# A change to a kernel

A Trainium2 kernel in raw Bass. Each change is traced through the code before it is run; then its result is given, and at the end why.

## The inputs

From the reference program:

~~~python
D_MODEL = 1024
BATCH = 1
SEQ = 512
DEPTH = 2
CHUNK = 64
N_A = DEPTH // 2
N_B = DEPTH - N_A
CONV_WIDTH = 3
N_HEADS = 16
HEAD_DIM = D_MODEL // N_HEADS
D_FF = -(-8 * D_MODEL // (3 * 256)) * 256
Q_BLOCK = 128
N_MOD = 6
LN_EPS = 1e-5
DEEPNORM_ALPHA = (2.0 * DEPTH) ** 0.25
DEEPNORM_BETA = (8.0 * DEPTH) ** -0.25
DEPTH_2 = 1
MLA_HEADS = 4
QK_NOPE = 128
QK_ROPE = 64
V_HEAD = 128
Q_LORA = 256
KV_LORA = 256
QK_HEAD = QK_NOPE + QK_ROPE
MLA_WIDTH = MLA_HEADS * V_HEAD
HG_HEADS = 4
HG_DK = 128
HG_DV = 128
HG_FDIM = HG_HEADS * HG_DK
HG_WIDTH = HG_HEADS * HG_DV
D_MIX = MLA_WIDTH + HG_WIDTH
D_FF_2 = -(-8 * D_MODEL // (3 * 256)) * 256
PLE_DIM = 256
ROPE_THETA = 10000.0
EPS = 1e-6
IN_SIZES = (Q_LORA, KV_LORA, QK_ROPE, HG_FDIM, HG_FDIM, HG_FDIM, HG_WIDTH, HG_WIDTH)
D_IN = sum(IN_SIZES)
IN_SPLITS = tuple(int(v) for v in np.cumsum(IN_SIZES)[:-1])
_drawn_inputs = setup_inputs
def setup_inputs(seed=0):
    out = dict(first_inputs(seed))
    for name, value in second_inputs(seed + 1).items():
        if name != "x":
            out[name + "_2"] = value
    return out
def setup_inputs(seed=0):
    import zlib
    import numpy as np
    out = dict(_drawn_inputs(seed))
    spreads = {}
    factors = {'b_ada': 3.555,
     'b_ada_kv': 8.0,
     'w_k': 3.313,
     'w_f': 8.0,
     'b_f': 4.729,
     'attn_w_q': 3.316,
     'g_qa_2': 8.0,
     'g_kva_2': 8.0,
     'g_qn_2': 8.0,
     'g_kn_2': 8.0,
     'lb_param_2': 64.0,
     'g_ple_2': 200.0,
     'g_hgo_2': 8.0,
     'g_ffn_2': 7.414,
     'p_2': 3.195,
     'w_ple_gate_2': 4.554,
     'w_ple_proj_2': 3.2}
    for name, (base, spread) in spreads.items():
        noise = np.random.default_rng([zlib.crc32(name.encode()), seed]).standard_normal(out[name].shape)
        drawn = base * np.exp(spread * noise) if base else spread * noise
        out[name] = __import__('jax').numpy.asarray(drawn.astype(out[name].dtype))
    for name, factor in factors.items():
        out[name] = (out[name] * factor).astype(out[name].dtype)
    return out
~~~

## The kernel

This version passes the check below. Parts that the changes do not touch are left out, as marked.

~~~python
from contextlib import ExitStack
import numpy as np
import concourse.bass as bass
from concourse import mybir
F32 = mybir.dt.float32
F32R = mybir.dt.float32r
I32 = mybir.dt.int32
ALU = mybir.AluOpType
ACT = mybir.ActivationFunctionType
AX = mybir.AxisListType
P = 128
S = 512
D = 1024
DT = D // P
TT = S // P
F = 2816
FT = F // P
FFN_PARTS = ((0, 12), (12, 10))
ALPHA = 4.0 ** 0.25
LN_EPS, RMS_EPS = 1e-5, 1e-6
FOX_HEADS, FOX_DIM = 16, 64
MLA_HEADS, NOPE, ROPE, VH = 4, 128, 64, 128
QK_HEAD = NOPE + ROPE
HG_HEADS, CHUNK = 4, 64
NCH = S // CHUNK
MASKED = -1e30
COL = 256
SLOT = 2048
GS = 1024
C_IDENT, C_ONES, C_MEAN, C_MASK, C_TRIF, C_TRIB, C_ROT, C_RESET, C_FREQ = 0, 128, 256, 384, 512, 576, 640, 704, 1216
C_COLS = 1217
# ... lines 32 to 58 left out
class Queue:
    def __init__(self, sem):
        self.sem, self.items, self.count = sem, [], 0
    def do(self, emit, *after):
        self.count += 1
        self.items.append((emit, list(flat(after)), self.sem, 1))
        return (self.sem, self.count)
    def quiet(self, emit, *after):
        self.items.append((emit, list(flat(after)), None, 0))
    def dma(self, out, in_, sem, *after):
        self.items.append((lambda e: e.dma_start(out, in_), list(flat(after)), sem, 16))
    def wait(self, *after):
        self.items.append((None, list(flat(after)), None, 0))
    def play(self, engine):
        seen = {}
        for emit, after, sem, by in self.items:
# ... lines 75 to 81 left out
            if emit is not None:
                ins = emit(engine)
                if by:
                    ins.then_inc(sem, by)
class TensorQueue(Queue):
    def mm(self, out, w, x, start, stop, *after, signal=False, shared=False):
        put = self.do if signal else self.quiet
        return put(lambda e: e.matmul(out, w, x, start=start, stop=stop, skip_group_check=shared), *after)
    def turn(self, out, x, ident, *after, signal=False):
        put = self.do if signal else self.quiet
        return put(lambda e: e.transpose(out, x, ident), *after)
class VecQueue(Queue):
    def tt(self, out, a, b, op, *after):
        return self.do(lambda e: e.tensor_tensor(out, a, b, op), *after)
    def ts(self, out, a, s1, op0, s2, op1, *after):
        if op1 is None:
            return self.do(lambda e: e.tensor_scalar(out, a, s1, None, op0), *after)
        return self.do(lambda e: e.tensor_scalar(out, a, s1, s2, op0, op1), *after)
    def stt(self, out, a, s, b, op0, op1, *after):
        return self.do(lambda e: e.scalar_tensor_tensor(out=out, in0=a, scalar=s, in1=b, op0=op0, op1=op1), *after)
# ... lines 102 to 107 stand in the diff
    def __init__(self, ap, home=None, start=0):
        self.ap, self.home, self.start, self.ready, self.free = ap, home, start, [], []
    @property
    def old(self):
        return self.ready + self.free
    def wrote(self, *marks):
        self.ready, self.free = list(marks), []
    def read(self, *marks):
        self.free += marks
class Ring:
    def __init__(self, bufs):
        self.bufs, self.n = bufs, 0
    def next(self):
        self.n += 1
        return self.bufs[(self.n - 1) % len(self.bufs)]
class Chunk:
    pass
def view(bufs, n, width):
    a = bufs[0].start
    return bufs[0].home[:, a:a + n * width].rearrange("p (n w) -> p n w", n=n)
def wide(ap):
    return ap.unsqueeze(2).to_broadcast((P, NCH, CHUNK))
def take_over(new, old):
    for a, b in zip(new, old):
        a.ready, a.free = [], list(b.old)
def program(nc, t, out):
    with ExitStack() as ctx:
        sem = lambda name: ctx.enter_context(nc.semaphore(name))
        pe, act = TensorQueue(sem("pe_done")), ActQueue(sem("act_done"))
        dve, pool = VecQueue(sem("dve_done")), VecQueue(sem("pool_done"))
        sp = Queue(None)
        place = [(nc.sbuf_base + 63) // 64 * 64]
        def at(name, cols, dt, offset=None):
            if offset is None:
                offset = place[0]
                place[0] += (cols * 4 + 63) // 64 * 64
            h = nc.alloc_sbuf_tensor_at(name, [P, cols], dt, offset=offset)
            return h, offset
# ... lines 146 to 150 left out
        X = tiles(at("stream", DT * S, F32)[0], DT)
        oh, off = at("operand_hi", DT * S, F32R)
        ol, off2 = at("operand_lo", DT * S, F32R)
        H_hi, H_lo = tiles(oh, DT), tiles(ol, DT)
        A = tiles(at("operand_scratch", 2 * DT * S, F32, off)[0], 2 * DT)
        gh, off = at("hidden_hi", 12 * S, F32R)
        gl, off2 = at("hidden_lo", 12 * S, F32R)
        G_hi, G_lo = tiles(gh, 12), tiles(gl, 12)
        G = tiles(at("hidden_scratch", 24 * S, F32, off)[0], 24)
        eh, off = at("scratch", 22 * S, F32)
        E = tiles(eh, 22)
        m_raw = [Buf(at(f"mod_raw{i}", 2 * GS, F32, off + i * 2 * GS * 4)[0]) for i in range(2)]
        m_acc = [Buf(at(f"mod_acc{i}", GS, F32, off + (4 + i) * GS * 4)[0]) for i in range(2)]
        cst = at("constants", C_COLS, F32)[0]
        vecs = at("vectors", 256, F32)[0]
        mods = at("modulations", 14 * DT, F32)[0]
# ... lines 167 to 173 stand in the diff
        fgate_hi = at("forget_w_hi", DT * FOX_HEADS, F32R)[0]
        fgate_lo = at("forget_w_lo", DT * FOX_HEADS, F32R)[0]
        B = [Buf(ctx.enter_context(nc.psum_tensor(f"bank{i}", [P, S], F32))) for i in range(8)]
        ident, ones, mean_w = (cst[:, c:c + P] for c in (C_IDENT, C_ONES, C_MEAN))
        ones_col = cst[:, C_ONES:C_ONES + 1]
        s_small, s_x, s_pos, s_p, s_wf, s_out = (sem(n) for n in ("s_small", "s_x", "s_pos", "s_p", "s_wf", "s_out"))
# ... lines 180 to 185 left out
        COLUMN = {}
        def rows(table, names):
            r = 0
            for name in names:
                src = t[name]
# ... lines 191 to 216 left out
        def vcol(name, i=0, n=1, rows=P):
            c = COLUMN[name] + i
            return vecs[0:rows, c:c + n]
# ... lines 220 to 223 left out
        class Modulation:
            def __init__(self):
                self.loaded, self.step_n, self.pending = 0, 0, None
                self.sems = [sem("mod_load0"), sem("mod_load1")]
                self.ready = {}
                self.vec_ready = None
            def load(self):
# ... lines 231 to 238 left out
                sp.dma(b.ap[:, :].rearrange("p (k n) -> p k n", k=2), src, self.sems[g % 2], b.old)
# ... lines 240 to 282 left out
        def plain(w, k0, kt, c0, nc_):
            src = w.rearrange("(k p) n -> p k n", p=P)[:, k0:k0 + kt, c0:c0 + nc_]
# ... lines 285 to 306 left out
        plan_full("fox_v", t["w_v"], span(0, D))
        plan_full("fox_o", t["attn_w_o"][0], span(0, D))
        plan_ffn("ffn1", t["ffn_w_gate"][1], t["ffn_w_up"][1], t["ffn_w_down"][1])
        w_in = t["w_in_2"][0]
        Z0 = 576
# ... lines 312 to 319 stand in the diff
            ((lambda r, k=k: r[:, k * 1024:(k + 1) * 1024].rearrange("p (h n) -> p h n", h=MLA_HEADS)[:, :, 0:QK_HEAD]),
             wqb[k]) for k in range(2)]))
        plan.append(("mla_kv",) + plain(t["w_kvb_2"][0], 0, 2, 0, 1024))
        plan_full("mix_o", t["w_o_2"][0], span(0, D))
        plan_ffn("ffn2", t["w_gate_2"][0], t["w_up_2"][0], t["w_down_2"][0])
        plan.append(("ple_proj",) + plain(t["w_ple_proj_2"][0], 0, 2, 0, 1024))
        plan_full("ple_gate", t["w_ple_gate_2"][0], span(0, D))
        class Weights:
            def __init__(self):
                self.sems = [sem(f"w_load{i}") for i in range(3)]
# ... lines 330 to 332 left out
            def load(self, j):
# ... lines 334 to 336 left out
                for dst, src in plan[j][3]:
                    sp.dma(dst(w_raw[s]), src, self.sems[s], self.raw_used.get(j - 3))
                    self.total[s] += 16
                self.raw_ready[j] = (self.sems[s], self.total[s])
            def cut(self, j):
                if j >= len(plan) or j in self.split:
                    return
                n = plan[j][1] * plan[j][2]
                raw, hi, lo = w_raw[j % 3][:, 0:n], w_hi[j % 2][:, 0:n], w_lo[j % 2][:, 0:n]
                before = self.used.get(j - 2)
                m_hi = act.act(hi, raw, ACT.Copy, self.raw_ready[j], before)
# ... lines 348 to 354 stand in the diff
                self.load(i)
                self.cut(i)
# ... lines 357 to 363 stand in the diff
                ck.hi = w_hi[i % 2][:, 0:kt * cols_].rearrange("p (k n) -> p k n", k=kt)
                ck.lo = w_lo[i % 2][:, 0:kt * cols_].rearrange("p (k n) -> p k n", k=kt)
                ck.kt, ck.ready, ck.i = kt, self.split[i], i
                return ck
            def done(self, ck, mark):
                self.used[ck.i] = mark
        wts = Weights()
        lin = Ring(B[0:4])
        def product(name, hi, lo, ntiles, banks=None, start=True, stop=True, ck=None):
            ck = ck or wts.take(name)
            banks = banks or [lin.next() for _ in range(ntiles)]
            for k in range(ck.kt):
                for n, b in enumerate(banks):
                    wh, wl = (w[:, k, n * P:(n + 1) * P] for w in (ck.hi, ck.lo))
                    first = start and k == 0
                    last = k == ck.kt - 1
                    pe.mm(b.ap[:, :], wh, hi[k].ap, first, False, ck.ready, hi[k].ready, b.old if first else None)
                    pe.mm(b.ap[:, :], wl, hi[k].ap, False, False)
                    m = pe.mm(b.ap[:, :], wh, lo[k].ap, False, stop and last, lo[k].ready,
                              signal=last)
                    if last and stop:
                        b.wrote(m)
            for k in range(ck.kt):
                hi[k].read(m)
# ... lines 388 to 398 stand in the diff
                    pe.mm(b.ap[:, 0:n], xh, pick(ck.hi, k), k == 0, False, ck.ready, hi[k].ready, b.old if k == 0 else None)
                    pe.mm(b.ap[:, 0:n], xh, pick(ck.lo, k), False, False)
                    m = pe.mm(b.ap[:, 0:n], xl, pick(ck.hi, k), False, last, lo[k].ready, signal=last)
                b.wrote(m)
                store(i, b)
            for k in range(ck.kt):
                hi[k].read(m)
                lo[k].read(m)
            wts.done(ck, m)
        def split_tile(full, hi, lo, rows=slice(0, P), low=pool):
            m1 = act.act(hi.ap[rows, :], full.ap[rows, :], ACT.Copy, full.ready, hi.old)
            m2 = low.tt(lo.ap[rows, :], full.ap[rows, :], hi.ap[rows, :].bitcast(F32), ALU.subtract,
                        full.ready, m1, lo.old)
            full.read(m1, m2)
            hi.wrote(m1)
# ... lines 414 to 445 stand in the diff
            for d in range(DT):
                a, b = scale[:, d:d + 1], shift[:, d:d + 1]
                full = full_ring.next()
                m0 = pool.ts(full.ap, X[d].ap, a, ALU.mult, b, ALU.add, X[d].ready, full.old, ready)
                full.wrote(m0)
                m1 = act.act(H_hi[d].ap, X[d].ap, ACT.Identity, X[d].ready, ready, H_hi[d].old, scale=a, bias=b)
                m2 = dve.tt(H_lo[d].ap, full.ap, H_hi[d].ap.bitcast(F32), ALU.subtract, m0, m1, H_lo[d].old)
# ... lines 453 to 510 left out
        def residual(name, hi, lo, gate, gate_ready, after_tile, kparts=1):
            for j in range(DT // 2):
                banks = None
                for h in range(kparts):
                    ck = wts.take(name)
                    banks = product(None, hi[h * ck.kt:], lo[h * ck.kt:], 2, banks, h == 0, h == kparts - 1, ck=ck)
                for n, b in enumerate(banks):
                    d = 2 * j + n
                    if gate is None:
                        m = dve.tt(X[d].ap, b.ap[:, :], X[d].ap, ALU.add, b.ready, X[d].old)
                    else:
                        m = dve.stt(X[d].ap, b.ap[:, :], gate[:, d:d + 1], X[d].ap, ALU.mult, ALU.add,
                                    b.ready, X[d].old, gate_ready)
                    b.read(m)
                    X[d].wrote(m)
                    after_tile(d)
# ... lines 527 to 565 left out
        for b in G_hi + G_lo:
            b.free += [(pe.sem, pe.count)]
# ... lines 568 to 638 left out
            def keep(i, b, j=j):
                m = act.act(v_nat[:, i, j * COL:(j + 1) * COL], b.ap[:, 0:COL], ACT.Copy, b.ready, d_v.old)
                b.read(m)
                v_marks.append(m)
# ... lines 643 to 652 left out
        m1 = act.act(wf_hi, wf_ap, ACT.Copy, (s_wf, 16))
        m2 = dve.tt(wf_lo, wf_ap, wf_hi.bitcast(F32), ALU.subtract, (s_wf, 16), m1)
# ... lines 655 to 678 left out
        m1 = act.act(fe.ap[R, :], fz.ap[R, :], ACT.Abs, m, fe.old)
        m1 = act.act(fe.ap[R, :], fe.ap[R, :], ACT.Exp, m1, scale=-1.0)
        m1 = dve.ts(fe.ap[R, :], fe.ap[R, :], 1.0, ALU.add, None, None, m1)
        m1 = act.act(fe.ap[R, :], fe.ap[R, :], ACT.Ln, m1)
# ... lines 683 to 694 left out
        sc_ring = Ring([B[0], B[1]])
        t_banks = [B[2], B[3], B[4], B[5]]
# ... lines 697 to 777 left out
        o_old, d_soft = {}, [Buf(None), Buf(None)]
# ... lines 779 to 787 left out
        for b in G_hi + G_lo:
            b.free += [(pe.sem, pe.count)]
# ... lines 790 to 818 left out
        RR = slice(0, ROPE)
        rope_cos, rope_sin = E[18], E[19]
# ... lines 821 to 836 left out
        m1 = act.act(rope_sin.ap[RR, :], ang.ap[RR, :], ACT.Sin, m, rope_sin.old)
        m = act.act(turns.ap[RR, :], ang.ap[RR, :], ACT.Abs, m)
        m = dve.ts(turns.ap[RR, :], turns.ap[RR, :], -1.0, ALU.mult, float(np.pi / 2), ALU.add, m)
        m2 = act.act(rope_cos.ap[RR, :], turns.ap[RR, :], ACT.Sin, m, rope_cos.old)
# ... lines 841 to 844 left out
        c0 = COLUMN["lb_param_2"]
# ... lines 846 to 849 left out
        m1 = dve.tt(e1, l1, lmax, ALU.subtract, m)
        m0 = act.act(e0, e0, ACT.Exp, m0)
        m1 = act.act(e1, e1, ACT.Exp, m1)
# ... lines 853 to 857 left out
        hq, ff, fb_, hg = G[4:8], G[8:12], G[16:20], G[20:24]
        hv, lat, kr = E[0:4], E[4:8], E[8]
        v2 = view(hv, TT, S)
        def keep_all(name, bufs, func, then=None):
            for j in range(len(bufs) // 2):
                for n, b in enumerate(product(name, H_hi, H_lo, 2)):
                    o = bufs[2 * j + n]
                    m = act.act(o.ap, b.ap[:, :], func, b.ready, o.old)
                    o.wrote(m)
                    b.read(m)
                    if then:
                        then(2 * j + n, o)
# ... lines 870 to 876 left out
        for j in range(2):
            def keep_v(i, b, j=j):
                m = act.act(v2[:, i, j * COL:(j + 1) * COL], b.ap[:, 0:COL], ACT.Copy, b.ready, [x.old for x in hv])
                b.read(m)
                hv_marks.append(m)
            product_tokens("z_v", H_hi, H_lo, keep_v)
        def gate_of(direction):
            def then(h, o):
                i = direction * HG_HEADS + h
# ... lines 886 to 1048 stand in the diff
            m = pool.ts(kk.ap, f.ap, -1.0, ALU.mult, 1.0, ALU.add, f.ready, kk.old)
            kk.wrote(m)
            m1 = act.act(lf.ap, f.ap, ACT.Ln, f.ready, lf.old)
            lf.wrote(m1)
            f.read(m, m1)
            m = dve.do(lambda e: e.tensor_tensor_scan(bs.ap, cst[:, C_RESET:C_RESET + S], lf.ap, 0.0, ALU.mult, ALU.add),
# ... lines 1055 to 1058 left out
                m = dve.tt(ch(bs.ap), ch(lf.ap), wide(decay[:, 8:16]), ALU.add, m0)
            lf.wrote(m)
            bs.wrote(m)
            last = CHUNK - 1 if fwd else 0
            mid = CHUNK // 2 - 1 if fwd else CHUNK // 2
            at_last, at_mid = wide(ch(bs.ap)[:, :, last]), wide(ch(bs.ap)[:, :, mid])
# ... lines 1065 to 1072 stand in the diff
            q = hq[h]
            m = dve.tt(eq.ap, eq.ap, q.ap, ALU.mult, m2, q.ready)
            eq.wrote(m)
            q.read(m)
            m = dve.tt(ek.ap, ek.ap, kk.ap, ALU.mult, m1, kk.ready)
            ek.wrote(m)
            kk.read(m)
            m = pool.tt(eb.ap, eb.ap, q.ap, ALU.mult, m4, q.ready)
            eb.wrote(m)
            q.read(m)
# ... lines 1083 to 1090 stand in the diff
                m = pe.mm(b.ap[r, o], ek.ap[:, c], eq.ap[:, c], True, True, ek.ready, eq.ready, b.old, signal=(n == NCH - 1))
            b.wrote(m)
            ek.read(m)
            eq.read(m)
            tri = cst[:, (C_TRIF if fwd else C_TRIB):(C_TRIF if fwd else C_TRIB) + CHUNK]
            for half in range(2):
                r = slice(half * CHUNK, (half + 1) * CHUNK)
                m = dve.tt(am.ap[r, :].rearrange("p (i c) -> p i c", i=TT)[:, :, half * CHUNK:(half + 1) * CHUNK],
                           b.ap[r, 0:TT * CHUNK].rearrange("p (i c) -> p i c", i=TT),
# ... lines 1100 to 1106 stand in the diff
            b.wrote(m)
            el.read(m)
            m = act.act(kt_.ap, b.ap[:, :], ACT.Copy, b.ready, kt_.old)
# ... lines 1110 to 1116 stand in the diff
                          signal=(n >= NCH - 2))
# ... lines 1118 to 1137 stand in the diff
            for i in range(TT):
                c = slice(i * P, (i + 1) * P)
                pe.mm(outs.ap[:, c], v2[:, i, h * P:(h + 1) * P], am.ap[:, c], True, False, am.ready, hv_marks,
                      outs.old if i == 0 else None, shared=True)
                before = [n for n in (2 * i, 2 * i + 1) if n in state]
                for n in before:
                    c = slice(n * CHUNK, (n + 1) * CHUNK)
                    m = pe.mm(outs.ap[:, c], where(n), eb.ap[:, c], False, n == before[-1], state[n], eb.ready,
                              signal=True, shared=True)
# ... lines 1147 to 1177 stand in the diff
            b.free += [(pe.sem, pe.count), (dve.sem, dve.count), (act.sem, act.count), (pool.sem, pool.count)]
        ffn("ffn2", None, None, square_tile)
        rms_operand(vcol("g_ple_2", 0, DT))
        p_nat = view(E, TT, 2 * P)
        e_old = [b.old for b in E[0:2]]
        sp.dma(p_nat, t["p_2"].rearrange("l a (i p) d -> p (l a i) d", p=P), s_p, e_old)
        for k in range(2):
            b = B[6]
            for i in range(TT):
                m = pe.turn(b.ap[:, i * P:(i + 1) * P], p_nat[:, i, k * P:(k + 1) * P], ident, (s_p, 16), b.old,
                            signal=(i == TT - 1))
            b.wrote(m)
            full = full_ring.next()
# ... lines 1191 to 1194 left out
        E[0].free += [(pe.sem, pe.count)]
        E[1].free += [(pe.sem, pe.count)]
        proj = E[2:10]
        ck = wts.take("ple_proj")
        for d in range(DT):
            b = lin.next()
            c = slice(d * P, (d + 1) * P)
            for k in range(2):
                pe.mm(b.ap[:, :], ck.hi[:, k, c], G_hi[k].ap, k == 0, False, ck.ready, G_hi[k].ready, b.old)
                pe.mm(b.ap[:, :], ck.lo[:, k, c], G_hi[k].ap, False, False)
                mq = pe.mm(b.ap[:, :], ck.hi[:, k, c], G_lo[k].ap, False, k == 1, G_lo[k].ready, signal=(k == 1))
# ... lines 1206 to 1224 left out
        for i in range(TT):
            for half in range(2):
                b = turn_ring.next()
                for n in range(4):
                    d = 4 * half + n
                    m = pe.turn(b.ap[:, n * P:(n + 1) * P], X[d].ap[:, i * P:(i + 1) * P], ident, X[d].ready, b.old,
                                signal=(n == 3))
# ... lines 1232 to 1275 left out
~~~

## The check

Each version is built for the chip and then run in the instruction-level simulator with its race detector on. The run must end, and the outputs must be finite and agree with the reference within bounds. A version can fail by a data race, a semaphore race, a deadlock, NaN or inf, wrong values, a read of memory that it has not written, or a refusal by the build. The simulator fills memory that was never written with NaN and refuses most reads of bytes that still belong to an earlier tile.

## Change 1, to the kernel above

~~~diff
--- before.py
+++ after.py
@@ -102,6 +102,8 @@
     def copy(self, out, a, *after):
         return self.do(lambda e: e.tensor_copy(out, a), *after)
 class ActQueue(Queue):
+    def preload(self, name):
+        self.quiet(lambda e: e.preload_act_table_set(name))
     def act(self, out, a, func, *after, scale=1.0, bias=0.0, accum=None):
         return self.do(lambda e: e.activation(out, a, func, bias=bias, scale=scale, accum_out=accum), *after)
 class Buf:
@@ -167,7 +169,7 @@
         cols = at("columns", 256, F32)[0]
         c_act = at("c_act", 8, F32)[0]
         diag = at("diagonals", TT * P, F32)[0]
-        stat = at("stats", 64, F32)[0]
+        stat = at("stats", 128, F32)[0]
         sel = at("selectors", P, F32)[0]
         lows = at("lower_bounds", 64, F32)[0]
         decay = at("decay", 16, F32)[0]
@@ -312,8 +314,8 @@
         plan_full("z_cq", w_in, [0])
         plan_full("z_ckv", w_in, [256])
         plan_full("z_kr", w_in, [512], P)
-        for name, c0 in (("z_v", Z0 + 3 * 512), ("z_ff", Z0 + 512), ("z_fb", Z0 + 2 * 512),
-                         ("z_q", Z0), ("z_g", Z0 + 4 * 512)):
+        for name, c0 in (("z_v", Z0 + 3 * 512), ("z_q", Z0), ("z_g", Z0 + 4 * 512),
+                         ("z_ff", Z0 + 512), ("z_fb", Z0 + 2 * 512)):
             plan_full(name, w_in, span(c0, 512))
         wqb = t["w_qb_2"][0].rearrange("(k p) (h n) -> k p h n", p=P, h=MLA_HEADS)
         plan.append(("mla_q", 2, 1024, [
@@ -348,7 +350,7 @@
                 m_lo = dve.tt(lo, raw, hi.bitcast(F32), ALU.subtract, self.raw_ready[j], m_hi, before)
                 self.raw_used[j] = [m_hi, m_lo]
                 self.split[j] = [m_hi, m_lo]
-            def take(self, name):
+            def take(self, name, ahead=True):
                 i = self.n
                 self.n += 1
                 assert plan[i][0] == name, (plan[i][0], name)
@@ -357,7 +359,8 @@
                 self.load(i + 1)
                 self.load(i + 2)
                 self.load(i + 3)
-                self.cut(i + 1)
+                if ahead:
+                    self.cut(i + 1)
                 mod.step()
                 _, kt, cols_, _ = plan[i]
                 ck = Chunk()
@@ -388,11 +391,12 @@
                 lo[k].read(m)
             wts.done(ck, m)
             return banks
-        def product_tokens(name, hi, lo, store, ck=None, pick=None, n=COL):
+        def product_tokens(name, hi, lo, store, ck=None, pick=None, n=COL, ring=None):
             ck = ck or wts.take(name)
+            ring = ring or lin
             pick = pick or (lambda w, k: w[:, k, :])
             for i in range(TT):
-                b = lin.next()
+                b = ring.next()
                 for k in range(ck.kt):
                     xh, xl = hi[k].ap[:, i * P:(i + 1) * P], lo[k].ap[:, i * P:(i + 1) * P]
                     last = k == ck.kt - 1
@@ -414,32 +418,48 @@
             hi.read(m2)
             lo.wrote(m2)
         sq_ring = Ring(E[20:22])
-        def add_squares(ap, rows, ready, first, last):
+        def add_squares(ap, rows, ready, first, last, bank=None, c0=0, clear=True):
+            bank = bank or B[5]
             sq = sq_ring.next()
             m = act.act(sq.ap[0:rows, :], ap, ACT.Square, ready, sq.old)
             sq.wrote(m)
             for i in range(TT):
-                m2 = pe.mm(B[5].ap[:, i:i + 1], sq.ap[0:rows, i * P:(i + 1) * P], cst[0:rows, C_ONES:C_ONES + 1],
-                           first and i == 0, last, sq.ready, B[5].old if first and i == 0 else None,
+                start = first and i == 0 and clear
+                m2 = pe.mm(bank.ap[:, c0 + i:c0 + i + 1], sq.ap[0:rows, i * P:(i + 1) * P],
+                           cst[0:rows, C_ONES:C_ONES + 1], start, last, sq.ready, bank.old if start else None,
                            signal=(i == TT - 1), shared=True)
             sq.read(m2)
             if last:
-                B[5].wrote(m2)
+                bank.wrote(m2)
             return m
-        def inverse_root(n, eps):
-            m = dve.ts(stat[:, 0:TT], B[5].ap[:, 0:TT], 1.0 / n, ALU.mult, eps, ALU.add, B[5].ready, d_stat.old)
-            B[5].read(m)
-            m = act.act(stat[:, 4:4 + TT], stat[:, 0:TT], ACT.Sqrt, m)
-            m = dve.do(lambda e: e.reciprocal(stat[:, 8:8 + TT], stat[:, 4:4 + TT]), m)
+        def root_log(v, r, w, m):
+            m = act.act(r, v, ACT.Ln, m)
+            m = act.act(r, r, ACT.Exp, m, scale=-0.5)
+            m1 = dve.tt(w, r, r, ALU.mult, m)
+            m1 = dve.tt(w, w, v, ALU.mult, m1)
+            m1 = dve.ts(w, w, -0.5, ALU.mult, 1.5, ALU.add, m1)
+            return dve.tt(r, r, w, ALU.mult, m1)
+        def spread(r, bank, ready):
             for i in range(TT):
-                m1 = dve.ts(diag[:, i * P:(i + 1) * P], ident, stat[:, 8 + i:9 + i], ALU.mult, None, None, m, d_diag.old)
-            d_stat.wrote(m1)
+                m1 = dve.ts(diag[:, i * P:(i + 1) * P], ident, r[:, i:i + 1], ALU.mult, None, None, ready, d_diag.old)
             d_diag.wrote(m1)
             for i in range(TT):
-                m = pe.mm(B[4].ap[:, i * P:(i + 1) * P], ones, diag[:, i * P:(i + 1) * P], True, True,
-                          m1, B[4].old, signal=(i == TT - 1))
+                m = pe.mm(bank.ap[:, i * P:(i + 1) * P], ones, diag[:, i * P:(i + 1) * P], True, True,
+                          m1, bank.old, signal=(i == TT - 1))
             d_diag.read(m)
-            B[4].wrote(m)
+            bank.wrote(m)
+            return m1
+        def inverse_root(n, eps, sums=None, bank=None, log=False):
+            sums, bank = sums or B[5], bank or B[4]
+            v, r, w = (stat[:, 4 * i:4 * i + TT] for i in range(3))
+            m = dve.ts(v, sums.ap[:, 0:TT], 1.0 / n, ALU.mult, eps, ALU.add, sums.ready, d_stat.old)
+            sums.read(m)
+            if log:
+                m = root_log(v, r, w, m)
+            else:
+                m = act.act(r, v, ACT.Sqrt, m)
+                m = dve.do(lambda e: e.reciprocal(r, r), m)
+            d_stat.wrote(spread(r, bank, m))
         d_stat, d_diag = Buf(None), Buf(None)
         full_ring = Ring(E[13:16])
         def operand(scale, shift, ready):
@@ -886,163 +906,163 @@
                 m = pool.ts(o.ap, o.ap, oml[:, i:i + 1], ALU.mult, low[:, i:i + 1], ALU.add, o.ready, low_ready)
                 o.wrote(m)
             return then
+        keep_all("z_q", hq, ACT.Silu)
+        keep_all("z_g", hg, ACT.Silu)
         keep_all("z_ff", ff, ACT.Sigmoid, gate_of(0))
         keep_all("z_fb", fb_, ACT.Sigmoid, gate_of(1))
-        keep_all("z_q", hq, ACT.Silu)
-        keep_all("z_g", hg, ACT.Silu)
         for b, m in zip(hv, [hv_marks] * 4):
             b.wrote(*m)
         take_over(A, H_hi + H_lo)
         for b in A:
             b.free += [(pe.sem, pe.count)]
+        take_over(H_hi[0:4] + H_lo[0:4], A[0:4] + A[8:12])
         lat_hi = [Buf(G_hi[k].ap) for k in range(4)]
         lat_lo = [Buf(G_lo[k].ap) for k in range(4)]
         take_over(lat_hi, G[0:4])
         take_over(lat_lo, G[12:16])
-        for half, gain in ((0, "g_qa_2"), (1, "g_kva_2")):
-            for k in range(2):
-                x = lat[2 * half + k]
-                x.read(add_squares(x.ap, P, x.ready, k == 0, k == 1))
-            inverse_root(2 * P, RMS_EPS)
-            for k in range(2):
-                x, full = lat[2 * half + k], full_ring.next()
-                m = dve.stt(full.ap, x.ap, vcol(gain, k), B[4].ap[:, :], ALU.mult, ALU.mult, x.ready, B[4].ready, full.old)
-                full.wrote(m)
-                x.read(m)
-                B[4].read(m)
-                split_tile(full, lat_hi[2 * half + k], lat_lo[2 * half + k])
-        qn, qr, kn, mv = A[4:8], A[12:16], lat, E[9:13]
-        ck = wts.take("mla_q")
-        for h in range(MLA_HEADS):
-            for part, (dst, rows_) in enumerate(((qn[h], P), (qr[h], ROPE))):
-                b = lin.next()
-                c = slice(h * COL + part * P, h * COL + part * P + P)
+        act.preload("natural_log_exp_and_others")
+        def latent_attention():
+            sums, wide_bank, two = B[2], B[3], Ring(B[0:2])
+            qn_ring, P_ring, PT = Ring([E[4], E[6]]), Ring([E[13], E[14]]), A[4:8]
+            kn, qr, vh, rk = E[11], E[9], E[12], E[15]
+            rot_tmp = rk
+            pt = view(PT, TT, S)
+            for half, gain in ((0, "g_qa_2"), (1, "g_kva_2")):
                 for k in range(2):
-                    pe.mm(b.ap[:, :], ck.hi[:, k, c], lat_hi[k].ap, k == 0, False, ck.ready, lat_hi[k].ready, b.old)
-                    pe.mm(b.ap[:, :], ck.lo[:, k, c], lat_hi[k].ap, False, False)
-                    mq = pe.mm(b.ap[:, :], ck.hi[:, k, c], lat_lo[k].ap, False, k == 1, lat_lo[k].ready, signal=(k == 1))
-                b.wrote(mq)
-                m = act.act(dst.ap[0:rows_, :], b.ap[0:rows_, :], ACT.Copy, b.ready, dst.old)
-                b.read(m)
+                    x = lat[2 * half + k]
+                    x.read(add_squares(x.ap, P, x.ready, k == 0, k == 1, sums))
+                inverse_root(2 * P, RMS_EPS, sums, wide_bank, log=True)
+                for k in range(2):
+                    x, full = lat[2 * half + k], lat[2 * half + k]
+                    m = dve.stt(full.ap, x.ap, vcol(gain, k), wide_bank.ap[:, :], ALU.mult, ALU.mult,
+                                x.old, wide_bank.ready)
+                    full.wrote(m)
+                    wide_bank.read(m)
+                    split_tile(full, lat_hi[2 * half + k], lat_lo[2 * half + k])
+                yield
+            def rotate(x, dst):
+                m = pe.mm(wide_bank.ap[RR, :], cst[RR, C_ROT:C_ROT + ROPE], x.ap[RR, :], True, True, x.ready,
+                          wide_bank.old, signal=True)
+                wide_bank.wrote(m)
+                y = rot_tmp
+                m = dve.tt(y.ap[RR, :], wide_bank.ap[RR, :], rope_sin.ap[RR, :], ALU.mult, wide_bank.ready,
+                           rope_sin.ready, y.old)
+                y.wrote(m)
+                wide_bank.read(m)
+                m = dve.tt(dst.ap[RR, :], x.ap[RR, :], rope_cos.ap[RR, :], ALU.mult, x.old, rope_cos.ready, dst.old)
+                rope_cos.read(m)
+                m = dve.tt(dst.ap[RR, :], dst.ap[RR, :], y.ap[RR, :], ALU.add, m, y.ready)
+                rope_sin.read(m)
+                y.read(m)
                 dst.wrote(m)
-        wts.done(ck, mq)
-        ck = wts.take("mla_kv")
-        for h in range(MLA_HEADS):
-            b = lin.next()
-            c = slice(h * COL, h * COL + P)
-            for k in range(2):
-                pe.mm(b.ap[:, :], ck.hi[:, k, c], lat_hi[2 + k].ap, k == 0, False, ck.ready, lat_hi[2 + k].ready, b.old)
-                pe.mm(b.ap[:, :], ck.lo[:, k, c], lat_hi[2 + k].ap, False, False)
-                m = pe.mm(b.ap[:, :], ck.hi[:, k, c], lat_lo[2 + k].ap, False, k == 1, lat_lo[2 + k].ready, signal=(k == 1))
-            b.wrote(m)
-            m = act.act(kn[h].ap, b.ap[:, :], ACT.Copy, b.ready, kn[h].old)
-            b.read(m)
-            kn[h].wrote(m)
-        mv_ap = view(mv, TT, S)
-        mv_marks = []
-        def keep_mv(i, b):
-            m = act.act(mv_ap[:, i, :], b.ap[:, :], ACT.Copy, b.ready, mv[i].old)
-            b.read(m)
-            mv[i].wrote(m)
-            mv_marks.append(m)
-        product_tokens(None, lat_hi[2:4], lat_lo[2:4], keep_mv, ck=ck, n=S,
-                       pick=lambda w, k: w[:, k, :].rearrange("p (h n) -> p h n", h=MLA_HEADS)[:, :, P:COL])
-        take_over(G[0:4], lat_hi)
-        take_over(G[12:16], lat_lo)
-        for b in G[0:4] + G[12:16]:
-            b.free += [(pe.sem, pe.count), (pool.sem, pool.count)]
-        tmp = Ring(G[0:4])
-        def rotate(x, dst):
-            m = pe.mm(B[6].ap[RR, :], cst[RR, C_ROT:C_ROT + ROPE], x.ap[RR, :], True, True, x.ready, B[6].old, signal=True)
-            B[6].wrote(m)
-            y = tmp.next()
-            m = dve.tt(y.ap[RR, :], B[6].ap[RR, :], rope_sin.ap[RR, :], ALU.mult, B[6].ready, rope_sin.ready, y.old)
-            y.wrote(m)
-            B[6].read(m)
-            m = dve.tt(dst.ap[RR, :], x.ap[RR, :], rope_cos.ap[RR, :], ALU.mult, x.old, rope_cos.ready, dst.old)
-            rope_cos.read(m)
-            m = dve.tt(dst.ap[RR, :], dst.ap[RR, :], y.ap[RR, :], ALU.add, m, y.ready)
-            y.read(m)
-            dst.wrote(m)
-        kg = E[13]
-        m = dve.ts(kg.ap[RR, :], kr.ap[RR, :], vcol("g_kn_2", 1, rows=ROPE), ALU.mult, None, None, kr.ready, kg.old)
-        kg.wrote(m)
-        rotate(kg, kg)
-        krh = [Buf(G[12 + h].ap) for h in range(MLA_HEADS)]
-        take_over(krh, G[12:16])
-        for h in range(MLA_HEADS):
-            for nope, ropep, gain, is_q in ((qn[h], qr[h], "g_qn_2", True), (kn[h], kr, "g_kn_2", False)):
-                nope.read(add_squares(nope.ap, P, nope.ready, True, False))
-                ropep.read(add_squares(ropep.ap[RR, :], ROPE, ropep.ready, False, True))
-                inverse_root(QK_HEAD, RMS_EPS)
-                m = dve.stt(nope.ap, nope.ap, vcol(gain), B[4].ap[:, :], ALU.mult, ALU.mult, nope.old, B[4].ready)
-                nope.wrote(m)
-                if is_q:
-                    m = dve.stt(ropep.ap[RR, :], ropep.ap[RR, :], vcol(gain, 1, rows=ROPE), B[4].ap[RR, :], ALU.mult,
-                                ALU.mult, ropep.old, B[4].ready)
-                    ropep.wrote(m)
-                    B[4].read(m)
-                    rotate(ropep, ropep)
-                else:
-                    m = dve.tt(krh[h].ap[RR, :], kg.ap[RR, :], B[4].ap[RR, :], ALU.mult, kg.ready, B[4].ready, krh[h].old)
-                    krh[h].wrote(m)
-                    kg.read(m)
-                    B[4].read(m)
-        pr4, pt4 = E[13:17], G[0:4]
-        for h in range(MLA_HEADS):
-            mx, rs = stat[:, 16:20], stat[:, 20:24]
-            for i in range(TT):
-                b = sc_ring.next()
-                q = slice(i * P, (i + 1) * P)
-                pe.mm(b.ap[:, :], qn[h].ap[:, q], kn[h].ap, True, False, qn[h].ready, kn[h].ready, b.old)
-                m = pe.mm(b.ap[:, :], qr[h].ap[RR, q], krh[h].ap[RR, :], False, True, qr[h].ready, krh[h].ready, signal=True)
+            kr.read(add_squares(kr.ap[RR, :], ROPE, kr.ready, True, True, sums))
+            m_kr = dve.copy(stat[:, 96:96 + TT], sums.ap[:, 0:TT], sums.ready)
+            sums.read(m_kr)
+            m = dve.ts(kr.ap[RR, :], kr.ap[RR, :], vcol("g_kn_2", 1, rows=ROPE), ALU.mult, None, None, kr.old)
+            kr.wrote(m)
+            rotate(kr, kr)
+            yield
+            ckq = wts.take("mla_q", ahead=False)
+            ckv = wts.take("mla_kv", ahead=False)
+            def project(ck, c, x0, b):
+                for k in range(2):
+                    xh, xl = lat_hi[x0 + k], lat_lo[x0 + k]
+                    pe.mm(b.ap[:, :], ck.hi[:, k, c], xh.ap, k == 0, False, ck.ready, xh.ready, b.old)
+                    pe.mm(b.ap[:, :], ck.lo[:, k, c], xh.ap, False, False)
+                    m = pe.mm(b.ap[:, :], ck.hi[:, k, c], xl.ap, False, k == 1, xl.ready, signal=(k == 1))
                 b.wrote(m)
-                qn[h].read(m)
-                qr[h].read(m)
-                kn[h].read(m)
-                krh[h].read(m)
-                m = dve.do(lambda e, b=b, i=i: e.reduce_max(mx[:, i:i + 1], b.ap[:, :], AX.X), b.ready, d_soft[0].old)
-                m = dve.ts(mx[:, i:i + 1], mx[:, i:i + 1], -(QK_HEAD ** -0.5), ALU.mult, None, None, m)
-                m = act.act(pr4[i].ap, b.ap[:, :], ACT.Exp, m, b.ready, pr4[i].old, bias=mx[:, i:i + 1],
-                            scale=QK_HEAD ** -0.5, accum=rs[:, i:i + 1])
-                b.read(m)
-                m = dve.do(lambda e, i=i: e.reciprocal(rs[:, i:i + 1], rs[:, i:i + 1]), m)
-                m = dve.ts(pr4[i].ap, pr4[i].ap, rs[:, i:i + 1], ALU.mult, None, None, m)
-                pr4[i].wrote(m)
-            d_soft[0].wrote(m)
-            for j in range(TT):
-                b = t_banks[j]
+                return m
+            for h in range(MLA_HEADS):
+                qn = qn_ring.next()
+                for part, (dst, rows_, src, x0, gain, gi) in enumerate((
+                        (qn, P, ckq, 0, "g_qn_2", 0), (qr, ROPE, ckq, 0, "g_qn_2", 1), (kn, P, ckv, 2, "g_kn_2", 0))):
+                    b = two.next()
+                    m_ck = project(src, slice(h * COL + (P if part == 1 else 0), h * COL + (P if part == 1 else 0) + P), x0, b)
+                    m1 = add_squares(b.ap[0:rows_, :], rows_, b.ready, part != 1, part != 0, sums,
+                                     c0=(TT if part == 2 else 0), clear=(part == 0))
+                    m2 = dve.ts(dst.ap[0:rows_, :], b.ap[0:rows_, :], vcol(gain, gi, rows=rows_), ALU.mult, None, None,
+                                b.ready, dst.old)
+                    b.read(m1, m2)
+                    dst.wrote(m2)
+                wts.used[ckq.i] = m_ck
+                def keep(i, b):
+                    m = act.act(vh.ap[:, i * P:(i + 1) * P], b.ap[:, 0:P], ACT.Copy, b.ready, vh_old)
+                    b.read(m)
+                    marks.append(m)
+                vh_old, marks = vh.old, []
+                product_tokens(None, lat_hi[2:4], lat_lo[2:4], keep, ck=ckv, n=P, ring=two,
+                               pick=lambda w, k: w[:, k, h * COL + P:(h + 1) * COL])
+                vh.wrote(*marks)
+                yield
+                v8, r8, w8, rq, mx, rs = (stat[:, c:c + n] for c, n in ((48, 8), (56, 8), (64, 8), (72, 8), (80, 4), (84, 4)))
+                m = dve.tt(w8[:, TT:2 * TT], sums.ap[:, TT:2 * TT], stat[:, 96:96 + TT], ALU.add, sums.ready, d_mla.old, m_kr)
+                m1 = dve.ts(v8[:, 0:TT], sums.ap[:, 0:TT], 1.0 / QK_HEAD, ALU.mult, RMS_EPS, ALU.add, sums.ready, d_mla.old)
+                sums.read(m, m1)
+                m = dve.ts(v8[:, TT:2 * TT], w8[:, TT:2 * TT], 1.0 / QK_HEAD, ALU.mult, RMS_EPS, ALU.add, m)
+                m = root_log(v8, r8, w8, [m, m1])
+                m_rq = dve.ts(rq[:, 0:TT], r8[:, 0:TT], QK_HEAD ** -0.5, ALU.mult, None, None, m)
+                m_rn = dve.ts(rq[:, TT:2 * TT], r8[:, 0:TT], -QK_HEAD ** -0.5, ALU.mult, None, None, m)
+                rotate(qr, qr)
+                spread(r8[:, TT:2 * TT], wide_bank, m)
+                m = act.act(rk.ap, wide_bank.ap[:, :], ACT.Copy, wide_bank.ready, rk.old)
+                wide_bank.read(m)
+                rk.wrote(m)
+                yield
                 for i in range(TT):
-                    m = pe.turn(b.ap[:, i * P:(i + 1) * P], pr4[i].ap[:, j * P:(j + 1) * P], ident, pr4[i].ready, b.old,
-                                signal=True)
-                    pr4[i].read(m)
-                b.wrote(m)
-                if j % 2 == 0:
-                    m = act.act(pt4[j].ap, b.ap[:, :], ACT.Copy, b.ready, pt4[j].old)
-                else:
-                    m = dve.copy(pt4[j].ap, b.ap[:, :], b.ready, pt4[j].old)
-                b.read(m)
-                pt4[j].wrote(m)
-            for j in range(TT):
-                m = pe.mm(B[6].ap[:, :], mv_ap[:, j, h * P:(h + 1) * P], pt4[j].ap, j == 0, j == TT - 1,
-                          pt4[j].ready, mv_marks, B[6].old, signal=True)
-                pt4[j].read(m)
-            B[6].wrote(m)
-            if h == 0:
-                take_over(H_hi[0:4] + H_lo[0:4], A[0:4] + A[8:12])
-            m1 = act.act(H_hi[h].ap, B[6].ap[:, :], ACT.Copy, B[6].ready, H_hi[h].old)
-            m2 = dve.tt(H_lo[h].ap, B[6].ap[:, :], H_hi[h].ap.bitcast(F32), ALU.subtract, B[6].ready, m1, H_lo[h].old)
-            B[6].read(m1, m2)
-            H_hi[h].wrote(m1)
-            H_hi[h].read(m2)
-            H_lo[h].wrote(m2)
-        for b in mv:
-            b.free += [(pe.sem, pe.count)]
-        take_over(H_hi[4:8] + H_lo[4:8], A[4:8] + A[12:16])
-        take_over(G[12:16], krh)
+                    b, pr = two.next(), P_ring.next()
+                    q = slice(i * P, (i + 1) * P)
+                    pe.mm(b.ap[:, :], qn.ap[:, q], kn.ap, True, False, qn.ready, kn.ready, b.old)
+                    m = pe.mm(b.ap[:, :], qr.ap[RR, q], kr.ap[RR, :], False, True, qr.ready, kr.ready, signal=True)
+                    b.wrote(m)
+                    for x in (qn, qr, kn, kr):
+                        x.read(m)
+                    m = dve.do(lambda e, b=b, i=i, pr=pr: e.tensor_tensor_reduce(
+                        pr.ap, b.ap[:, :], rk.ap, 1.0, -3.0e38, ALU.mult, ALU.max, mx[:, i:i + 1]),
+                        b.ready, rk.ready, pr.old, d_mla.old)
+                    b.read(m)
+                    rk.read(m)
+                    m = dve.tt(mx[:, i:i + 1], mx[:, i:i + 1], rq[:, TT + i:TT + i + 1], ALU.mult, m, m_rn)
+                    m = act.act(pr.ap, pr.ap, ACT.Exp, m, m_rq, bias=mx[:, i:i + 1], scale=rq[:, i:i + 1],
+                                accum=rs[:, i:i + 1])
+                    m_e = m
+                    m = dve.do(lambda e, i=i: e.reciprocal(rs[:, i:i + 1], rs[:, i:i + 1]), m)
+                    m = pool.ts(pr.ap, pr.ap, rs[:, i:i + 1], ALU.mult, None, None, m)
+                    pr.wrote(m)
+                    m_last = m
+                    if i % 2 == 1:
+                        yield
+                    for j in range(TT):
+                        m = pe.turn(sums.ap[:, j * P:(j + 1) * P], pr.ap[:, j * P:(j + 1) * P], ident, pr.ready,
+                                    sums.old, signal=(j == TT - 1))
+                    pr.read(m)
+                    sums.wrote(m)
+                    m = act.act(pt[:, :, q], sums.ap[:, :].rearrange("p (j n) -> p j n", j=TT), ACT.Copy, sums.ready,
+                                [x.old for x in PT] if i == 0 else None)
+                    sums.read(m)
+                d_mla.wrote(m_last)
+                for x in PT:
+                    x.wrote(m)
+                for j in range(TT):
+                    m = pe.mm(wide_bank.ap[:, :], vh.ap[:, j * P:(j + 1) * P], PT[j].ap, j == 0, j == TT - 1,
+                              PT[j].ready, vh.ready, wide_bank.old if j == 0 else None, signal=True)
+                    PT[j].read(m)
+                vh.read(m)
+                wide_bank.wrote(m)
+                m1 = act.act(H_hi[h].ap, wide_bank.ap[:, :], ACT.Copy, wide_bank.ready, H_hi[h].old)
+                m2 = dve.tt(H_lo[h].ap, wide_bank.ap[:, :], H_hi[h].ap.bitcast(F32), ALU.subtract, wide_bank.ready, m1,
+                            H_lo[h].old)
+                wide_bank.read(m1, m2)
+                H_hi[h].wrote(m1)
+                H_hi[h].read(m2)
+                H_lo[h].wrote(m2)
+                yield
+        d_mla, d_decay = Buf(None), Buf(None)
         ch = lambda ap: ap.rearrange("p (n c) -> p n c", n=NCH)
+        am = E[17]
+        am.wrote(dve.do(lambda e: e.memset(am.ap, 0.0), am.old))
+        kk, bs, eq, ek, eb, el, lf, fwd_out = A[12:16] + [E[5], E[7], E[10], E[16]]
+        kt_, st0, st1 = lf, kk, bs
         def scan_head(h, direction, outs):
-            kk, lf, bs, eq, ek, eb, el, kt_, st0, st1 = hg_scratch
             fwd = direction == 0
             f = (ff if fwd else fb_)[h]
             order = list(range(NCH)) if fwd else list(range(NCH))[::-1]
@@ -1065,8 +1085,8 @@
             m = dve.tt(ch(eq.ap), ch(bs.ap), at_mid, ALU.subtract, bs.ready, eq.old)
             m1 = act.act(ek.ap, eq.ap, ACT.Exp, m, ek.old, scale=-1.0)
             m2 = act.act(eq.ap, eq.ap, ACT.Exp, m1)
-            m3 = dve.tt(ch(el.ap), at_last, ch(bs.ap), ALU.subtract, bs.ready, el.old)
-            m3 = act.act(el.ap, el.ap, ACT.Exp, m3)
+            m3_ = dve.tt(ch(el.ap), at_last, ch(bs.ap), ALU.subtract, bs.ready, el.old)
+            m3 = act.act(el.ap, el.ap, ACT.Exp, m3_)
             m4 = act.act(eb.ap, bs.ap, ACT.Exp, bs.ready, eb.old)
             m5 = act.act(decay[:, 0:NCH], ch(bs.ap)[:, :, last], ACT.Exp, bs.ready, d_decay.old)
             d_decay.wrote(m5)
@@ -1083,8 +1103,9 @@
             m = pool.tt(el.ap, el.ap, kk.ap, ALU.mult, m3, kk.ready)
             el.wrote(m)
             kk.read(m)
-            bs.read(m4, m5)
-            b = B[0]
+            bs.read(m3_, m4, m5)
+            yield
+            b = B[5]
             for n in range(NCH):
                 r, c = slice(CHUNK * (n % 2), CHUNK * (n % 2) + CHUNK), slice(n * CHUNK, (n + 1) * CHUNK)
                 o = slice(n // 2 * CHUNK, n // 2 * CHUNK + CHUNK)
@@ -1100,7 +1121,7 @@
                            tri[r, :].unsqueeze(1).to_broadcast((CHUNK, TT, CHUNK)), ALU.mult, b.ready, am.old)
                 b.read(m)
             am.wrote(m)
-            b = B[1]
+            b = B[4]
             for i in range(TT):
                 m = pe.turn(b.ap[:, i * P:(i + 1) * P], el.ap[:, i * P:(i + 1) * P], ident, el.ready, b.old,
                             signal=(i == TT - 1))
@@ -1110,7 +1131,7 @@
             b.read(m)
             kt_.wrote(m)
             for n in range(NCH):
-                b = B[2 + n % 2]
+                b = B[6 + n % 2]
                 r = slice(CHUNK * (n % 2), CHUNK * (n % 2) + CHUNK)
                 m = pe.mm(b.ap[:, n // 2 * P:(n // 2 + 1) * P], kt_.ap[r, n // 2 * P:(n // 2 + 1) * P],
                           v2[r, n // 2, h * P:(h + 1) * P], True, True, kt_.ready, hv_marks, b.old if n < 2 else None,
@@ -1118,20 +1139,21 @@
                 if n >= NCH - 2:
                     b.wrote(m)
             kt_.read(m)
+            yield
             state = {}
             where = lambda n: (st0 if n < 4 else st1).ap[:, n % 4 * P:(n % 4 + 1) * P]
             st_old = st0.old + st1.old
             m = None
             for a_, n in zip(order, order[1:]):
-                kv = B[2 + a_ % 2].ap[:, a_ // 2 * P:(a_ // 2 + 1) * P]
+                kv = B[6 + a_ % 2].ap[:, a_ // 2 * P:(a_ // 2 + 1) * P]
                 if not state:
-                    m = dve.copy(where(n), kv, B[2 + a_ % 2].ready, st_old)
+                    m = dve.copy(where(n), kv, B[6 + a_ % 2].ready, st_old)
                 else:
                     m = dve.stt(where(n), where(a_), decay[:, a_:a_ + 1], kv, ALU.mult, ALU.add, m, d_decay.ready,
-                                B[2 + a_ % 2].ready)
+                                B[6 + a_ % 2].ready)
                 state[n] = m
-            B[2].read(m)
-            B[3].read(m)
+            B[6].read(m)
+            B[7].read(m)
             d_decay.read(m)
             st0.wrote(m)
             st1.wrote(m)
@@ -1147,31 +1169,40 @@
             outs.wrote(m)
             for x in (am, st0, st1, eb):
                 x.read(m)
-        d_decay = Buf(None)
-        hg_scratch = E[9:19]
-        am = G[2]
-        am.wrote(dve.do(lambda e: e.memset(am.ap[:, :], 0.0), am.old))
-        for h in range(HG_HEADS):
-            scan_head(h, 0, B[6])
-            fwd_out = G[0]
-            m = act.act(fwd_out.ap, B[6].ap[:, :], ACT.Copy, B[6].ready, fwd_out.old)
-            B[6].read(m)
-            fwd_out.wrote(m)
-            scan_head(h, 1, B[6])
-            o = G[1]
-            m = dve.tt(o.ap, B[6].ap[:, :], fwd_out.ap, ALU.add, B[6].ready, fwd_out.ready, o.old)
-            B[6].read(m)
-            fwd_out.read(m)
-            o.wrote(m)
-            o.read(add_squares(o.ap, P, o.ready, True, True))
-            inverse_root(P, RMS_EPS)
-            m = dve.stt(o.ap, o.ap, vcol("g_hgo_2", h), B[4].ap[:, :], ALU.mult, ALU.mult, o.old, B[4].ready)
-            B[4].read(m)
-            m = dve.tt(o.ap, o.ap, hg[h].ap, ALU.mult, m, hg[h].ready)
-            o.wrote(m)
-            hg[h].read(m)
-            split_tile(o, H_hi[4 + h], H_lo[4 + h])
-        residual("mix_o", H_hi, H_lo, None, None, square_tile)
+        r_hi, r_lo = [], []
+        def recurrence():
+            for h in range(HG_HEADS):
+                yield from scan_head(h, 0, B[4])
+                m = act.act(fwd_out.ap, B[4].ap[:, :], ACT.Copy, B[4].ready, fwd_out.old)
+                B[4].read(m)
+                fwd_out.wrote(m)
+                yield
+                yield from scan_head(h, 1, B[4])
+                o = fwd_out
+                m = dve.tt(o.ap, B[4].ap[:, :], o.ap, ALU.add, B[4].ready, o.ready)
+                B[4].read(m)
+                o.wrote(m)
+                o.read(add_squares(o.ap, P, o.ready, True, True, B[5]))
+                inverse_root(P, RMS_EPS, B[5], B[5], log=True)
+                m = dve.stt(o.ap, o.ap, vcol("g_hgo_2", h), B[5].ap[:, :], ALU.mult, ALU.mult, o.old, B[5].ready)
+                B[5].read(m)
+                m = dve.tt(o.ap, o.ap, hg[h].ap, ALU.mult, m, hg[h].ready)
+                o.wrote(m)
+                hg[h].read(m)
+                r_hi.append(Buf(G_hi[4 + h].ap))
+                r_lo.append(Buf(G_hi[8 + h].ap))
+                take_over([r_hi[h], r_lo[h]], [hq[h], ff[h]])
+                split_tile(o, r_hi[h], r_lo[h])
+                yield
+        attention, recur = latent_attention(), recurrence()
+        for _ in range(3):
+            next(attention)
+        live = [recur, attention]
+        while live:
+            for g in list(live):
+                if next(g, "end") == "end":
+                    live.remove(g)
+        residual("mix_o", H_hi[0:4] + r_hi, H_lo[0:4] + r_lo, None, None, square_tile)
         rms_operand(vcol("g_ffn_2", 0, DT))
         take_over(G_hi + G_lo, G)
         for b in G_hi + G_lo:
~~~

### Trace

1. The hunks in order.
 - `preload` queues a table load on ACT. `stat` grows from 64 to 128 columns.
 - The plan order becomes z_v, z_q, z_g, z_ff, z_fb.
 - `take` gets `ahead`; `product_tokens` gets `ring`.
 - `add_squares` gets bank, column and clear arguments. The inverse root is split into `root_log` and `spread`.
 - The `keep_all` calls are reordered. H_hi/H_lo[0:4] are taken over early.
 - MLA becomes a generator on B[0:4], with E[4], E[6], E[8], E[9], E[11:16] and A[4:8].
 - The scan uses B[4:8], A[12:16], E[5], E[7], E[10], E[16], E[17]. `kt_` aliases lf, st0 aliases kk, st1 aliases bs.
 - The recurrent result goes to r_hi/r_lo in G[4:12]. `residual` reads mixed lists.

2. Weight order. The calls z_v, z_q, z_g, z_ff, z_fb match the plan. With mla_q at index i, the last z_fb take has already cut i. `take("mla_q", ahead=False)` loads i+1 to i+3. The mla_kv take cuts i+1 into the other slot of two, after `used.get(i-1)`, the last z_fb chunk. Both chunks then stay live. No later cut happens until mix_o, index i+2, which waits for `used[i]`. `wts.used[ckq.i] = m_ck` is a PE mark from the last head's ckv projection, later than every ckq read. The Trainium skill states that matmuls complete in program order, so this covers them. Index i+3 waits on `wts.done(ck, m)` for mla_kv. Closed.

3. Could the two generators overlap in SBUF? Attention advances three times first: q latent, kv latent, then rope key. Each latent is scaled in place after `x.old`, which holds the Square mark, and `split_tile` records its readers on the same Buf. Only then does the scan write E[5] (eb) and E[7] (el), through `eb.old` and `el.old`. qn uses E[4] and E[6]. PT is A[4:8], attention output is A[0:4] and A[8:12], and the scan holds A[12:16]. These are disjoint.

4. Scan aliases. kk is read by the ek product (DVE) and the el product (pool), both recorded, and `st_old` takes `st0.old`. bs now records `m3_`, m4 and m5. Its first reader, the eq subtraction, precedes ACT m1, which the later DVE product waits for. lf is last touched by the mark given to `lf.wrote(m)`, and `kt_.old` is the same object. For head 0 forward, middle n=3 and last n=7, states lie in kk for n<4 and in bs from 4 on. PE readers are recorded before the next pool write of kk. The full wait on the bs scan is in a line left out.

5. Banks of the scan. B[5] holds scores, B[4] the transposes and then the outputs. The ACT copy to `kt_` is recorded by `b.read(m)`, and the first output matmul waits `outs.old`, which includes it. B[6] and B[7] hold kv, and the DVE mark goes on both. The norm uses B[5] for sums and spread. `sums.read(m)` precedes `bank.old`, so overwriting the sums waits for their reader.

6. Accumulation bits in B[2]. Part 0, i=0 has start true, clearing the bank; i=1..3 overwrite columns 1 to 3. Part 1 accumulates in 0..3. Part 2 has clear=False, so columns 4..7 find clear bits and overwrite. The Trainium skill's PSUM page gives exactly this rule for groups on disjoint columns. After the transposes fill B[2], the next head's part 0 clears again, after `bank.old`.

7. Statistics. v8 is 48:56, r8 56:64, w8 64:72, rq 72:80, mx 80:84, rs 84:88, kr sums 96:100, all below 128 and all written before use. q uses columns 0:4; key columns 4:8 add m_kr. Reuse in head 1 waits d_mla, the pool mark of i=3, which follows that head's exp and reciprocal. r8's earlier spread reads precede the DVE marks ACT waits for. `inverse_root` is not split by a yield, and d_stat and d_diag guard shared columns.

8. Values. Gains go on before normalisation while squares use raw data, including `kr.read(add_squares(...))` before its gain. Rotation commutes with a per-token scale. Key scale is multiplied along columns by rk, query scale enters through exp's scale, and a maximum times a negative factor gives the bias. The Newton step is r(1.5 - 0.5vr²), correct. pt column block q of tile j holds keys j and queries i, which fits the final matmul with vh.

9. rk is also the rotation temporary. `rotate(qr, qr)` marks its DVE read, then the ACT copy waits `rk.old`. The transposed write of qr follows a DVE wait on the PE rotation matmul, so its unrecorded PE read is closed.

10. Projection banks: ACT Square waits `b.ready`, and `m2 = dve.ts(dst.ap..., b.ap..., b.ready, dst.old)` waits the same mark. Do ACT and DVE read B[0] or B[1] together? Nothing orders m1 against m2. The Trainium skill says even two reads of one bank and quadrant by different engines collide on the chip. Both are reads, so no byte is modified and the values are determined under either order; whether the detector reports read against read is not settled by the printed code. This remains the open risk. The next PE write waits for both marks.

11. Removed takeover of H_hi/H_lo[4:8] from A. After the residual, do the next writes run ahead of PT or scan readers? They need square sums over every X tile, whose PE matmuls follow all PT and state reads, and the scratch DVE, ACT and pool results all feed earlier PE work. That chain closes it. r_hi sits in G[4:8] after hq[h], r_lo in G[8:12] after ff[h]; both inputs of that head are finished. The later G release adds counts of all four engines.

12. Engine legality: pool touches only SBUF in `pool.ts(pr.ap...)`. `tensor_tensor_reduce` takes one PSUM and one SBUF input, within the VectorE rule. The preload's builder signature is not printed.

13. Forecast: no unordered write, stale read or cyclic wait follows from the printed lines. The riskiest new accesses by overlap are A[12:16] and H_lo[4:8], closed by the PE chain of step 11. The parallel bank reads of step 10 weigh against a pass without being certain to fail the detector. A pass is more likely than not.

Verdict before the run: it passes the check (chance of passing: 66 in 100).

### Result

The version failed with a data race.

~~~text
PsumBankConflict: PSUM bank conflict (core 0): DVE READ(bank0) and the earlier Activation READ(bank0) both use PSUM bank 0, partitions 0-31, and nothing orders them: the earlier instruction is Activation instruction #547 and engine DVE is only synchronized with Activation instructions through #546.
Prior Instruction I-12563 : ACT Activation wait:S[pe_done]>=644 out=[dt.float32@scratch_63_set+10752:[[11264, 128], [1, 512]]] in=[dt.float32@bank0_set:[[512, 128], [1, 512]], 0, 1, 0] func=ActivationFunctionType.Square  update:S[act_done]++1
Current Instruction I-15183 : DVE TensorScalarPtr wait:S[pe_done]>=644 out=[dt.float32@scratch_63_set+2048:[[11264, 128], [1, 512]]] in=[dt.float32@bank0_set:[[512, 128], [1, 512]], dt.float32@vectors_69_set+248:[[256, 128], [1, 1]]] op0=AluOpType.mult reverse0=False op1=AluOpType.bypass reverse1=False apply_transpose=False is_tensor_scalar_addr=False is_scalar_tensor_tensor=False is_tensor_tensor_scan=False negate_second_output=False  update:S[dve_done]++1
~~~

## Trying a fix

Step 10 found it: the Square, ACT #547, and the gain TensorScalarPtr on DVE read `bank0` after the same `pe_done` 644, while DVE knows ACT only through #546. The gain must also wait for `m1`; the other printed ACT and DVE reads of one bank are already ordered.

~~~diff
--- before.py
+++ after.py
@@ -982,5 +982,5 @@
                                      c0=(TT if part == 2 else 0), clear=(part == 0))
                     m2 = dve.ts(dst.ap[0:rows_, :], b.ap[0:rows_, :], vcol(gain, gi, rows=rows_), ALU.mult, None, None,
-                                b.ready, dst.old)
+                                b.ready, m1, dst.old)
                     b.read(m1, m2)
                     dst.wrote(m2)
~~~

`add_squares` returns the mark of the Square itself, so DVE starts its read of B[0] or B[1] after the ACT read, in all three parts of every head. The Square is queued earlier and waits on nothing that follows it, so no cycle arises, and no memory or value changes. What remains is a second fault later in the interleaved generators or in left-out lines, which the first stop may have hidden. Chance of passing: 82 in 100.

The patched version passed the check.

The run confirms that the wait on `m1` cures the fault and that no further fault stops the check; the patched version was not run on a chip. The patch gives up the freedom of the gain's read of B[0] or B[1] to overlap the Square, in the three parts of each head. The DVE work queued behind the gain waits for the Square with it. The rest of the change stands.

## Why change 1 failed

The deciding rule is in the message and in the Trainium skill's PSUM page: two engines may not be in one bank and quadrant unordered, reads against reads included.

A chip is exposed too. The PSUM page measured ScalarE-read with VectorE-read raising `PSUM_COLLISION`, with mostly wrong data for the readers when the streams overlap. Nothing in the code keeps this pair apart on a chip, but no chip run shows whether the two reads overlap in time.

Before the change, one ACT copy emptied the bank and the Square read SBUF.

The trace in hindsight. Step 10 found the pair and its missing edge, then misjudged it. It said that "no byte is modified and the values are determined under either order" and left read against read open. The values are not determined, because readers that collide can get wrong data. The result reports the conflict as a data race, which the check's text lists as a failure. `b.read(m1, m2)` only holds back the next writer of the bank and orders nothing between the two readers. Step 13 looked for an "unordered write, stale read or cyclic wait", a list that leaves out unordered reads of one bank, and weighed the pair as a mere risk, although the missing wait does not depend on the schedule.

Two smaller slips. Step 9 speaks of a "transposed write of qr", but `rotate` writes it with plain `dve.tt` calls. Step 1 omits `E[5]` and `E[7]` from the attention's buffers, though `lat` is `E[4:8]`; step 3 treats them correctly.

To carry over. When a change makes a second engine read a PSUM bank directly instead of an SBUF copy, check that a wait, or a chain of waits, orders the two readers. A shared wait on the producing matmul does not order them, and unordered reads by two engines in one bank and quadrant are a conflict.
